# Hybrid attention layer with dilated-window heads and index-selected latent-KV heads

A Trainium2 kernel in raw Bass, and a series of changes to it. Each change is traced through the code, then its result is given.

The kernel projects a normalised 1024-row input chunk by chunk, runs eight heads under a dilated-window mask and eight heads over keys chosen by an indexer, gates both branches, and applies the output projection, the residual and a final norm. The sync queue loads weight rows, the scalar engine multiplies each by its gain and `w_high` rounds it, the Pool's `w_low` forms the remainder, and PE multiplies with both parts. Projections run as chunks of four tile pairs with eight weight steps each; `evac` takes each finished pair out of PSUM, and index transposes and scores are spread over the steps by `IDX_STEPS`. Transposes share a small ring of PSUM banks described by `USES`, with `s_fa` and `s_fv` counting the banks that scalar and vector have released. Hand-placed semaphores order the engines, so each engine's queue order and each wait's count decide whether the run ends.

## The inputs

The reference program's inputs, by name, type and shape:

~~~text
x: float32 [1, 1024, 1024]
positions: int32 [1, 1024]
norm_in_gain: float32 [1, 1024]
w_in: float32 [1, 1024, 3524]
kv_norm_gain: float32 [1, 128]
w_uk: float32 [1, 128, 64]
w_uv: float32 [1, 8, 128, 64]
idx_k_norm_gain: float32 [1, 64]
branch_norm_gain_a: float32 [1, 512]
branch_norm_gain_b: float32 [1, 512]
w_out: float32 [1, 1024, 1024]
final_norm_gain: float32 [1024]
~~~

## The kernel

This version passes the check below. Parts that the changes do not touch are left out, as marked.

~~~python
import math
import numpy as np
import concourse.bass as bass
from concourse import mybir
from contextlib import ExitStack
F32 = mybir.dt.float32
F32R = mybir.dt.float32r
BF16 = mybir.dt.bfloat16
I32 = mybir.dt.int32
U8 = mybir.dt.uint8
ALU = mybir.AluOpType
ACT = mybir.ActivationFunctionType
P = 128
SEQ = 1024
D = 1024
HD = 64
HA = HB = 8
WIDTH = HA * HD
ROT, HALF = HD // 4, HD // 8
IH = 4
LAT = 128
TOPK = min(256, SEQ // 4)
EPS = 1e-6
THETA = 500000.0
PATTERNS = ((128, 1), (512, 4), (2048, 16))
SPLITS = (WIDTH, WIDTH, WIDTH, WIDTH, WIDTH, LAT, WIDTH, IH * HD, HD, IH)
OFF = [0]
# ... lines 28 to 30 left out
T = SEQ // P
KT = D // P
SCALE = HD ** -0.5
BIG = 1e30
FILL = -3e38
IDXW = IH * HD + HD + IH + LAT
CH_IDX, CH_QA, CH_KA, CH_VA, CH_QB, CH_ZA, CH_ZB, CH_OUT0, CH_OUT1 = range(9)
NIN = 7
CHUNK_COL = {CH_QA: QA0, CH_KA: KA0, CH_VA: VA0, CH_QB: QB0, CH_ZA: ZA0, CH_ZB: ZB0}
CHUNK_W = [IDXW] + [512] * 8
CI_IQ, CI_IK, CI_IW, CI_CKV = 0, IH * HD, IH * HD + HD, IH * HD + HD + IH
NSTAGE = 3
SPILL = 4
SEL = range(TOPK // P, T)
NSEL = len(SEL)
SOFF = {}
# ... lines 47 to 50 left out
STOT = _o
IDX_GROUPS = [(t, k0, min(512, (t + 1) * P - k0)) for t in SEL for k0 in range(0, (t + 1) * P, 512)]
TORD = (7, 0, 6, 1, 5, 2, 4, 3)
HEADS = HA + HB
UNITS = [(head, t) for head in range(HEADS) for t in TORD]
NU = len(UNITS)
TIE_PARTS = 6
TIE_AT = {3 + 5 * n // 3: n for n in range(TIE_PARTS * NSEL)}
LAG_T, LAG_V = 3, 4
SM_SLOTS, PT_SLOTS = 4, 3
PT_PARTS = [[(b, min(4, t + 1 - b)) for b in range(0, t + 1, 4)] for _, t in UNITS]
def prep_names(head):
    return [("q", head, g) for g in range(2)] + [("k", head, g) for g in range(2) if head < HA]
def side_uses(i):
    if i >= NU:
        return []
    head, j = divmod(i, T)
    names = []
    if head == 0 and j < 2:
        names.append(("kbt", j))
    if head + 1 < HEADS and 2 <= j < 2 + len(prep_names(head + 1)):
        names.append(prep_names(head + 1)[j - 2])
    if head < HA and j == 6:
        names.append(("vb", head))
    if head >= HA and j == 6:
        names.append(("ya", head - HA))
    return names
IDX_STEPS = {(CH_QA, 1, 3): [("ckv", 0), ("ik", 0), ("ckv", 1), ("ik", 1), ("iq", SEL[0])]}
for _i, (_t, _k0, _w) in enumerate(IDX_GROUPS):
    for _h in range(IH):
        _at = (CH_QA * 4 + 1) * KT + 6 + (IH * _i + _h) // 3
        _names = IDX_STEPS.setdefault((_at // (4 * KT), _at // KT % 4, _at % KT), [])
        if _h == 0 and _k0 == 0 and _t + 1 in SEL:
            _names.append(("iq", _t + 1))
        _names.append(("score", _i, _h))
IDX_STEPS[CH_VA, 0, 3] = [("kb",)]
X_STEPS = {(p, k): 2 * p + 2 + n for p in range(T // 2 - 1) for n, k in enumerate((1, 4) if p else (3, 6))}
IDX_TILES = ((0, T - 4), (T - 4, T - 2), (T - 2, T))
def transpose_uses():
    uses = [(("rows",), "V")]
    for t in range(T):
        uses += [(("x", t, g), "V") for g in range(2)]
    for key in sorted(IDX_STEPS):
        uses += [(n, "A" if n[0] in ("ckv", "kb") else "V") for n in IDX_STEPS[key] if n[0] != "score"]
    uses += [(n, "V") for n in prep_names(0)]
    for i in range(NU + LAG_T):
        uses += [(n, "A" if n[0] == "vb" else "V") for n in side_uses(i)]
        if i >= LAG_T:
            u = i - LAG_T
            uses += [(("p", u, n), "A" if part == (0, 4) else "V") for n, part in enumerate(PT_PARTS[u])]
    uses += [(("yb", t), "V") for t in range(T)]
    return uses
USES = transpose_uses()
USE_AT = {name: n for n, (name, _) in enumerate(USES)}
def bank_ring():
    banks, before, last = [], [], {}
    first, end = USE_AT[("q", 0, 0)], USE_AT[("yb", 0)]
    for n in range(len(USES)):
        ring = (1, 6, 5) if first <= n < end else (1, 6)
        bank = ring[(n - first) % len(ring)]
        banks.append(bank)
        before.append(last.get(bank))
        last[bank] = n
    return banks, before
USE_BANK, USE_BEFORE = bank_ring()
def freed(n):
    return sum(e == "A" for _, e in USES[:n + 1]), sum(e == "V" for _, e in USES[:n + 1])
def rounded(n):
    return sum(e == "V" and name[0] not in ("p", "rows") for name, e in USES[:n + 1])
def hybrid_layer(nc, x, positions, norm_in_gain, w_in, kv_norm_gain, w_uk, w_uv, idx_k_norm_gain,
                 branch_norm_gain_a, branch_norm_gain_b, w_out, final_norm_gain, out):
    ctx = ExitStack()
    base = (nc.sbuf_base + 63) // 64 * 64
    limit = nc.sbuf_usable_end
    K = 1024
    def at(name, shape, dt, offset):
        size = int(np.prod(shape[1:])) * mybir.dt.size(dt)
        assert base + offset + size <= limit, (name, base + offset + size, limit)
        return nc.alloc_sbuf_tensor_at(name, shape, dt, offset=base + offset)
    cursor = [0]
    def sb(name, shape, dt=F32):
        o = cursor[0]
        cursor[0] += (int(np.prod(shape[1:])) * mybir.dt.size(dt) + 31) // 32 * 32
        return at(name, shape, dt, o)
    def sem(name):
        return ctx.enter_context(nc.semaphore(name))
    with ctx:
# ... lines 138 to 154 left out
        rs_o = sb("rs_o", [P, T])
        iw = sb("iw", [P, T, IH])
        shift = sb("shift", [P, NU])
        denom = sb("denom", [P, HEADS, T])
# ... lines 159 to 168 left out
        ginT = sb("ginT", [P, KT])
        gyT = sb("gyT", [P, KT])
        ropeA = sb("ropeA", [P, HA, ROT])
        ropeB = sb("ropeB", [P, HA, ROT])
        o = (cursor[0] + 63) // 64 * 64
        whi = at("whi", [P, KT, 512], F32R, o)
        wlo = at("wlo", [P, KT, 512], F32R, o + 16 * K)
        wraw = at("wraw", [P, NSTAGE, 512], F32, o + 32 * K)
        R = o + (32 + 2 * NSTAGE) * K
        uhi = at("uhi", [P, KT, SEQ], F32R, R)
# ... lines 179 to 186 left out
        Q = R + 64 * K
        xraw = at("xraw", [P, T, D], F32, Q)
        qa = at("qa", [P, T, WIDTH], F32, Q)
        ka = at("ka", [P, T, WIDTH], F32, Q + 16 * K)
        qb = at("qb", [P, T, WIDTH], F32, Q + 16 * K)
        S = Q + 32 * K
# ... lines 193 to 202 left out
        V = S + 21 * K
# ... lines 204 to 210 left out
        W = V + 24 * K
        iqst = at("iqst", [P, 2, IH * P], F32R, W)
        posr = at("posr", [T, P], I32, W)
        posf = at("posf", [T, P], F32, W + 512)
        ang = at("ang", [P, T, HALF], F32, W + K)
# ... lines 216 to 227 left out
        spill = at("spill", [P, SPILL, 512], F32, W + 4352)
        za_in = at("za_in", [P, 2, 512], F32, W + 4352)
        zb_in = at("zb_in", [P, 2, T, HD], F32, W + 4352 + 4 * K)
        ysq = at("ysq", [P, 2, 512], BF16, W + 4352 + 8 * K)
        yhi = [at("yhi_a", [P, KT // 2, SEQ], F32R, V), at("yhi_b", [P, KT // 2, SEQ], F32R, R + 32 * K)]
        ylo = [at("ylo_a", [P, KT // 2, SEQ], F32R, R + 16 * K), at("ylo_b", [P, KT // 2, SEQ], F32R, R + 48 * K)]
        whi1 = at("whi1", [P, KT, 512], F32R, R)
        wlo1 = at("wlo1", [P, KT, 512], F32R, V + 16 * K)
        kdup = at("kdup", [P, 2, T, 2, HD], F32, W + 4352)
        wfirst = [at("wfirst0", [P, KT // 2, 512], F32, V + 16 * K),
                  at("wfirst1", [P, KT // 2, 512], F32, W + 4352)]
        psum = ctx.enter_context(nc.psum_tensor("psum", [P, 8, 512], F32))
        PROJ_BANKS = ((0, 7), (4, 5))
        OBANK = (0, 7)
        OUT_BANKS = ((4, 5), (2, 3), (0, 7))
        q_dram = nc.dram_tensor("qb_spill", [T, P, WIDTH], F32, kind="Internal").ap()
        z_dram = [nc.dram_tensor(f"z{b}_spill", [T, P, WIDTH], F32, kind="Internal").ap() for b in range(2)]
        s_x = [sem(f"x_in{t}") for t in range(T)]
        s_rows = sem("gain_and_positions_in")
        s_small = sem("small_in")
        s_wf = [sem(f"w_first{k}_in") for k in range(KT)]
        s_w = [sem(f"w_in{n}") for n in range(NSTAGE)]
        s_wg = sem("w_times_gain")
        s_whi = sem("w_rounded")
        s_wsplit = sem("w_split")
        s_wused = sem("w_used")
        s_const = sem("constants")
        s_ss = sem("x_squares")
        s_mean = sem("x_means")
        s_rs = sem("x_rstd")
        s_tr = sem("transposed")
        s_hi = sem("rounded_part")
        s_fa = sem("freed_by_act")
        s_fv = sem("freed_by_dve")
        s_proj = sem("projected")
        s_pev = sem("projection_out")
        s_rope = sem("roped")
# ... lines 265 to 306 left out
        def w_landing(n):
            c, k = divmod(n, KT)
            if c == 0:
                return wfirst[k // (KT // 2)][:, k % (KT // 2), 0:IDXW], s_wf[k], 32
            m = n - KT
            return wraw[:, m % NSTAGE, :], s_w[m % NSTAGE], 16 * (m // NSTAGE + 1)
        def tbank(name, lanes=slice(0, P)):
            return psum[lanes, USE_BANK[USE_AT[name]], :]
        def mask_of(head, t):
            n = (t + 1) * P
            if head < HA:
                return strip[:, SEQ - n:SEQ]
            if t in SOFF:
                return score[:, SOFF[t]:SOFF[t] + n]
            return causal[:, TOPK - n:TOPK]
        def w_split(c):
            return (whi1, wlo1) if c == CH_OUT1 else (whi, wlo)
        def proj_bank(c, t):
            return psum[:, PROJ_BANKS[((c * T + t) // 2) % 2][t % 2], 0:CHUNK_W[c]]
        @block.sync
        def _(sp):
            def load_w(g):
                c, k = divmod(g, KT)
                if g >= KT + NSTAGE:
                    sp.wait_ge(s_wsplit, g - NSTAGE + 1)
                dst, sw, _ = w_landing(g)
                rows = slice(k * P, (k + 1) * P)
                if c == CH_IDX:
                    sp.dma_start(dst[:, 0:CI_CKV], w_in[0, rows, IQ0:D_IN]).then_inc(sw, 16)
                    sp.dma_start(dst[:, CI_CKV:IDXW], w_in[0, rows, CKV0:CKV0 + LAT]).then_inc(sw, 16)
                elif c < NIN:
                    sp.dma_start(dst, w_in[0, rows, CHUNK_COL[c]:CHUNK_COL[c] + 512]).then_inc(sw, 16)
                else:
                    sp.dma_start(dst, w_out[0, rows, (c - NIN) * 512:(c - NIN + 1) * 512]).then_inc(sw, 16)
            sp.dma_start(ginr[:, :], norm_in_gain.rearrange("o (t p) -> (o t) p", p=P)).then_inc(s_rows, 16)
            for b, gain in enumerate((branch_norm_gain_a, branch_norm_gain_b)):
                sp.dma_start(gyr[b * KT // 2:(b + 1) * KT // 2, :],
                             gain.rearrange("o (t p) -> (o t) p", p=P)).then_inc(s_rows, 16)
            sp.dma_start(posr[:, :], positions.rearrange("o (t p) -> (o t) p", p=P)).then_inc(s_rows, 16)
            for k in range(KT):
                load_w(k)
            sp.wait_ge(s_x[T - 3], 16)
            sp.dma_start(g_kv[:, :], kv_norm_gain.to_broadcast([P, LAT])).then_inc(s_small, 16)
            sp.dma_start(g_ik[:, :], idx_k_norm_gain.to_broadcast([P, HD])).then_inc(s_small, 16)
            sp.dma_start(uk[:, :], w_uk[0]).then_inc(s_small, 16)
            sp.dma_start(uv[:, :, :], w_uv[0].rearrange("h c d -> c h d")).then_inc(s_small, 16)
            def store_spill(c, t):
                n = (c - CH_QB) * T + t
                if c == CH_QB:
                    sp.wait_ge(s_rope, 2 * T + t + 1)
                    dst = q_dram
                else:
                    sp.wait_ge(s_pev, c * T + t + 1)
                    dst = z_dram[c - CH_ZA]
                sp.dma_start(dst[t], spill[:, n % SPILL, :]).then_inc(s_spill[n % SPILL], 16)
            for c in range(NIN):
                for k in range(NSTAGE):
                    load_w((c + 1) * KT + k)
                for t in range(6 if c >= CH_QB else 0):
                    store_spill(c, t)
                for k in range(NSTAGE, KT):
                    load_w((c + 1) * KT + k)
                for t in range(6, T if c >= CH_QB else 0):
                    store_spill(c, t)
# ... lines 371 to 374 left out
            def load_za(t):
                if t >= 2:
                    sp.wait_ge(s_ya, t - 1)
                sp.dma_start(za_in[:, t % 2, :], z_dram[0][t]).then_inc(s_za[t % 2], 16)
            def load_zb(m):
                if m >= 2:
                    sp.wait_ge(s_yb, m - 1)
                sp.dma_start(zb_in[:, m % 2, :, :], z_dram[1][:, :, m * HD:(m + 1) * HD]
                             .rearrange("t p d -> p t d")).then_inc(s_zb[m % 2], 16)
            for m in range(HB):
                load_za(m)
                load_zb(m)
            for k in range(NSTAGE):
                load_w(CH_OUT1 * KT + k)
            xt = x[0].rearrange("(t p) n -> p t n", p=P)
            def load_residual(c, n):
                sp.dma_start(hres[c][:, 2 * n:2 * n + 2, :], xt[:, 2 * n:2 * n + 2, c * 512:(c + 1) * 512])\
                    .then_inc(s_xr[c][n], 16)
# ... lines 393 to 398 left out
            for n in range(T // 2):
                load_residual(0, n)
            for k in range(NSTAGE, KT):
                load_w(CH_OUT1 * KT + k)
            for t in range(T):
                sp.wait_ge(s_res, 2 * t + 2)
# ... lines 405 to 409 left out
        def _(pool):
# ... lines 411 to 426 left out
            g.iota(dist[:, :], pattern=[[-1, SEQ]], base=(T - 1) * P, channel_multiplier=1).then_inc(s_const, 1)
            def w_low(n):
                c, k = divmod(n, KT)
                pool.wait_ge(s_whi, n + 1)
                raw, hi = w_landing(n)[0], w_split(c)[0][:, k, 0:CHUNK_W[c]].bitcast(F32)
                g.tensor_tensor(w_split(c)[1][:, k, 0:CHUNK_W[c]], raw, hi, ALU.subtract).then_inc(s_wsplit, 1)
            def lows(c):
                for k in range(KT):
                    w_low(c * KT + k)
            def rstd(dst, src):
                return g.tensor_tensor(dst, src, neg_half[:, 0:src.shape[1]], ALU.pow)
            steps = [0]
            def rope(v, t, heads, done):
                shape = [P, heads, ROT]
                c = cosd[:, t, :, :].rearrange("p a b -> p (a b)").unsqueeze(1).to_broadcast(shape)
                s = sind[:, t, :, :].rearrange("p a b -> p (a b)").unsqueeze(1).to_broadcast(shape)
                g.tensor_tensor(ropeA[:, 0:heads, :], v[:, :, 0:ROT], c, ALU.mult).then_inc(s_ropei, 1)
                g.tensor_tensor(ropeB[:, 0:heads, :], v[:, :, 0:ROT], s, ALU.mult).then_inc(s_ropei, 1)
                pool.wait_ge(s_ropei, steps[0] + 2)
                g.tensor_tensor(v[:, :, 0:HALF], ropeA[:, 0:heads, 0:HALF], ropeB[:, 0:heads, HALF:ROT],
                                ALU.subtract).then_inc(s_ropei, 1)
                g.tensor_tensor(v[:, :, HALF:ROT], ropeA[:, 0:heads, HALF:ROT], ropeB[:, 0:heads, 0:HALF],
                                ALU.add).then_inc(done[0], 1)
                steps[0] += 3
                done[1] += 1
                pool.wait_ge(s_ropei, steps[0])
                pool.wait_ge(done[0], done[1])
            lows(CH_IDX)
            for t in range(T):
                pool.wait_ge(s_mean, t + 1)
                rstd(rs[:, t:t + 1], ms[:, t:t + 1]).then_inc(s_rs, 1)
            def double(head):
                if head == 1:
                    for n in range(SPILL):
                        pool.wait_ge(s_spill[n], 16 * 3 * T // SPILL)
                if head >= 2:
                    pool.wait_ge(s_tr, USE_AT[("k", head - 2, 1)] + 1)
                src = ka[:, :, head * HD:(head + 1) * HD].unsqueeze(2).to_broadcast([P, T, 2, HD])
                g.tensor_copy(kdup[:, head % 2] if head else kdup0[:, :, :, :], src).then_inc(s_kd, 1)
            roped, roped_i, roped_kb = [s_rope, 0], [s_roi, 0], [s_kbr, 0]
            def rope_tile(c, t):
                pool.wait_ge(s_pev, c * T + t + 1)
                v = {CH_QA: qa[:, t, :], CH_KA: ka[:, t, :], CH_QB: spill[:, t % SPILL, :]}[c]
                rope(v.rearrange("p (h d) -> p h d", d=HD), t, HA, roped)
            pool.wait_ge(s_sin, 4)
            for n, (t0, t1) in enumerate(IDX_TILES):
                for k in range(*((0, 0), (0, NSTAGE), (NSTAGE, KT))[n]):
                    w_low(CH_QA * KT + k)
                pool.wait_ge(s_mi, n + 1)
                g.tensor_tensor(*(m[:, :].rearrange("p (j t) -> p j t", t=T)[:, :, t0:t1]
                                  for m in (rs_i, ms_i, neg_half)), ALU.pow).then_inc(s_ri, 1)
                for t in range(t0, t1):
                    pool.wait_ge(s_ni, t + 1)
                    rope(proji[:, t, 0:CI_IW].rearrange("p (h d) -> p h d", d=HD), t, IH + 1, roped_i)
            for c in range(CH_QA, NIN):
                turned = c in (CH_QA, CH_KA, CH_QB)
                for t in range(6 if turned else 0):
                    rope_tile(c, t)
                for k in range(KT):
                    w_low((c + 1) * KT + k)
                    if c == CH_QA and k == 4:
                        for t in SEL:
                            last = max(i for i, grp in enumerate(IDX_GROUPS) if grp[0] == t)
                            pool.wait_ge(s_isum, IH * (last + 1))
                            d = score[:, SOFF[t] + t * P:SOFF[t] + (t + 1) * P]
                            g.affine_select(out=d, in_=d, compare_op=ALU.is_ge, fill=FILL, base=0,
                                            pattern=[[-1, P]], channel_multiplier=1).then_inc(s_ifill, 1)
                for t in range(6, T if turned else 0):
                    rope_tile(c, t)
                if c == CH_VA:
                    pool.wait_ge(s_fa, freed(USE_AT[("kb",)])[0])
                    for t in range(T):
                        rope(kb[:, t, :, :], t, 2, roped_kb)
                    double(0)
            for head in range(1, HA):
                double(head)
            pool.wait_ge(s_on, HA)
            for t in range(T):
                pool.wait_ge(s_za[t % 2], 16 * (t // 2 + 1))
                g.tensor_tensor(qa[:, t, :], qa[:, t, :], za_in[:, t % 2, :], ALU.mult).then_inc(s_ya, 1)
            def y_rstd(n, cols, squares):
                pool.wait_ge(s_yss, squares)
                m = ms_y[:, cols]
                g.tensor_scalar(m, m, 1.0 / WIDTH, EPS, ALU.mult, ALU.add).then_inc(s_ym, 1)
                pool.wait_ge(s_ym, n + 1)
                rstd(rs_y[:, cols], m).then_inc(s_yr, 1)
            y_rstd(0, slice(0, T), T)
            for t in range(T):
                y_rstd(t + 1, slice(T + t, T + t + 1), T + t + 1)
                w_low(CH_OUT1 * KT + t)
            for t in range(T):
                pool.wait_ge(s_hm, t + 1)
                rstd(rs_o[:, t:t + 1], ms_o[:, T + t:T + t + 1]).then_inc(s_hr, 1)
        @block.scalar
        def _(act):
            a = nc.scalar
            def w_high(n):
                c, k = divmod(n, KT)
                raw, landed, count = w_landing(n)
                act.wait_ge(landed, count)
                gain = (ginT if c < NIN else gyT)[:, k:k + 1]
                a.activation(raw, raw, ACT.Copy, scale=gain).then_inc(s_wg, 1)
                act.wait_ge(s_wg, n + 1)
                if c == CH_OUT1:
# ... lines 531 to 537 left out
            def part_high(name, dst):
                act.wait_ge(s_tr, USE_AT[name] + 1)
                a.activation(dst, tbank(name, slice(0, dst.shape[0])), ACT.Copy).then_inc(s_hi, 1)
            def bank_copy(name, dst):
                act.wait_ge(s_tr, USE_AT[name] + 1)
                a.activation(dst, tbank(name)[:, 0:dst.free_size()], ACT.Copy).then_inc(s_fa, 1)
            def squares(t):
                if t >= 2:
                    act.wait_ge(s_ss, t - 1)
                a.activation(xsq[:, t % 2, :], xraw[:, t, :], ACT.Square, accum_out=ms[:, t:t + 1])\
                    .then_inc(s_ss, 1)
            def x_load(t):
                act.dma_start(xraw[:, t, :], x[0, t * P:(t + 1) * P, :]).then_inc(s_x[t], 16)
            def x_high(t):
                for gg in range(2):
                    part_high(("x", t, gg), uhi[:, 4 * gg:4 * gg + 4, t * P:(t + 1) * P])
            x_load(0)
            x_load(1)
            act.wait_ge(s_fv, freed(USE_AT[("rows",)])[1])
            for t in range(2):
                w_high(2 * t)
                x_high(t)
                w_high(2 * t + 1)
            for k in range(4, KT):
                w_high(k)
                x_load(k - 2)
            x_load(6)
            x_load(7)
            squares(0)
            squares(1)
# ... lines 568 to 571 left out
            def evac(c, t):
                act.wait_ge(s_proj, c * T + t + 1)
                fn, n = ACT.Copy, (c - CH_QB) * T + t
                if c == CH_IDX:
                    act.wait_ge(s_rs, t + 1)
                    dst = proji[:, t, :]
                elif c in (CH_QA, CH_KA):
                    dst = (qa if c == CH_QA else ka)[:, t, :]
                elif c == CH_VA:
                    act.wait_ge(s_isum, IH * len(IDX_GROUPS))
                    dst = va[:, t, :]
                else:
                    if n >= SPILL:
                        act.wait_ge(s_spill[n % SPILL], 16 * (n // SPILL))
                    dst = spill[:, n % SPILL, :]
                    fn = ACT.Copy if c == CH_QB else ACT.Silu
                a.activation(dst, proj_bank(c, t), fn, scale=rs[:, t:t + 1]).then_inc(s_pev, 1)
            def idx_step(name):
                if name[0] == "ckv":
                    bank_copy(name, ckvT[:, name[1] * 512:(name[1] + 1) * 512])
                elif name[0] == "kb":
                    act.wait_ge(s_tr, USE_AT[name] + 1)
                    src = tbank(name).rearrange("p (t d) -> p t d", d=HD).unsqueeze(2).to_broadcast([P, T, 2, HD])
                    a.activation(kb[:, :, :, :], src, ACT.Copy).then_inc(s_fa, 1)
                elif name[0] == "ik":
                    part_high(name, ikhi[:, name[1] * 512:(name[1] + 1) * 512])
                elif name[0] == "iq":
                    t = name[1]
                    if t - 2 in SEL:
                        last = max(i for i, grp in enumerate(IDX_GROUPS) if grp[0] == t - 2)
                        act.wait_ge(s_isc, IH * (last + 1))
                    part_high(name, iqst[0:HD, t % 2, :])
                else:
                    n, w = IH * name[1] + name[2], IDX_GROUPS[name[1]][2]
                    act.wait_ge(s_isc, n + 1)
                    if n >= 4:
                        act.wait_ge(s_isum, n - 3)
                    a.activation(relu[:, n % 4, 0:w], psum[:, 2 + n % 2, 0:w], ACT.Relu).then_inc(s_rel, 1)
            for c in range(NIN):
                for p in range(4):
                    for k in range(KT):
                        if k == KT - 1:
                            evac(c, 2 * p)
                            evac(c, 2 * p + 1)
                        if c == 0 and (p, k) in X_STEPS:
                            x_high(X_STEPS[p, k])
                            squares(X_STEPS[p, k])
                        if p == 3:
                            w_high((c + 1) * KT + k)
                        for name in IDX_STEPS.get((c, p, k), ()):
                            idx_step(name)
            def side(name):
                kind, head = name[0], name[1]
                if kind == "vb":
                    bank_copy(name, vb[:, head, :])
                    return
                if kind == "kbt":
                    part_high(name, kbhi[:, head * 512:(head + 1) * 512])
                    return
                if kind == "ya":
                    part_high(name, yhi[0][:, :, head * P:(head + 1) * P])
                    return
                cols = slice(name[2] * 512, (name[2] + 1) * 512)
                if head >= 2:
                    act.wait_ge(s_sc, T * (head - 1))
                part_high(name, qst[0:HD, head % 2, cols] if kind == "q" else khi[:, head % 2, cols])
            def y_squares(b, t):
                n = b * T + t
                if b == 0:
                    act.wait_ge(s_ya, t + 1)
                if n >= 2:
                    act.wait_ge(s_yss, n - 1)
                a.activation(ysq[:, n % 2, :], (qa if b == 0 else qb)[:, t, :], ACT.Square,
                             accum_out=ms_y[:, n:n + 1]).then_inc(s_yss, 1)
            for name in prep_names(0):
                side(name)
            for i in range(NU + LAG_T):
                for name in side_uses(i):
                    side(name)
                if i >= LAG_T:
                    u = i - LAG_T
                    for n, (b, nb) in enumerate(PT_PARTS[u]):
                        if USES[USE_AT[("p", u, n)]][1] == "A":
                            if u >= PT_SLOTS:
                                act.wait_ge(s_pv, u - PT_SLOTS + 1)
                            bank_copy(("p", u, n), pt[:, u % PT_SLOTS, b * P:(b + nb) * P])
                if i < NU:
# ... lines 659 to 661 left out
                    a.activation(v, v, ACT.Exp, bias=shift[:, i:i + 1], scale=-1.0,
                                 accum_out=denom[:, head, t:t + 1]).then_inc(s_ex, 1)
                    if head >= HA and i % T == T - 1:
                        y_squares(0, head - HA)
            def yb_high(t):
                part_high(("yb", t), yhi[1][:, :, t * P:(t + 1) * P])
# ... lines 668 to 683 left out
        def _(pe):
            te = nc.tensor
            def bank_free(name):
                before = USE_BEFORE[USE_AT[name]]
                if before is not None:
                    by_act, by_dve = freed(before)
                    if by_act:
                        pe.wait_ge(s_fa, by_act)
                    if by_dve:
                        pe.wait_ge(s_fv, by_dve)
            def turn(name, tiles):
                bank_free(name)
                b = tbank(name)
                for j, v in enumerate(tiles):
                    ins = te.matmul(b[0:v.shape[1], j * P:(j + 1) * P], v, ident[:, :], start=True, stop=True,
                                    is_transpose=True)
                ins.then_inc(s_tr, 1)
            def both(v):
                return v.rearrange("p a d -> p (a d)")
            def x_turn(t):
                pe.wait_ge(s_x[t], 16)
                for gg in range(2):
                    turn(("x", t, gg), [xraw[:, t, (4 * gg + j) * P:(4 * gg + j + 1) * P] for j in range(4)])
            def pair(c, p, src_ready):
                q = c * 4 + p
# ... lines 709 to 809 left out
            def p_turn(u):
                pe.wait_ge(s_ex, u + 1)
                for n, (b, nb) in enumerate(PT_PARTS[u]):
                    turn(("p", u, n), [sm[:, u % SM_SLOTS, (b + j) * P:(b + j + 1) * P] for j in range(nb)])
            def values(u):
# ... lines 815 to 817 left out
                pe.wait_ge(s_fv, by_dve)
                if u % T == 0 and head >= 2:
                    pe.wait_ge(s_on, head - 1)
                v = va if head < HA else vb
                cols = slice(head % HA * HD, (head % HA + 1) * HD)
                dst = psum[:, OBANK[head % 2], t * HD:(t + 1) * HD]
                for b in range(t + 1):
# ... lines 825 to 827 left out
            pe.wait_ge(s_rope, 2 * T)
            for n, name in enumerate(prep_names(0)):
                if n == 2:
                    pe.wait_ge(s_pev, NIN * T)
# ... lines 832 to 841 left out
            def yb_turn(t):
                if t == 0:
                    pe.wait_ge(s_yb, HB)
                turn(("yb", t), [qb[:, t, j * P:(j + 1) * P] for j in range(4)])
            def out_part(n, b):
                c, t = CH_OUT0 + n // T, n % T
                hi, lo = w_split(c)
                if b == 0 and n == 0:
                    pe.wait_ge(s_fv, freed(USE_AT[("ya", T - 1)])[1])
                if b == 0 and n == 2:
                    pe.wait_ge(s_on, HEADS)
                if b == 0 and n >= 3:
                    pe.wait_ge(s_h, n - 2)
                if b == 1 and c == CH_OUT0:
                    pe.wait_ge(s_fv, freed(USE_AT[("yb", t)])[1])
                dst, cols = psum[:, OUT_BANKS[n % 3][b], :], slice(t * P, (t + 1) * P)
                for j in range(KT // 2):
                    k = b * KT // 2 + j
# ... lines 860 to 874 left out
            yb_turn(3)
            for n in range(2, 2 * T):
                if n + 1 < 2 * T:
                    out_part(n + 1, 0)
                out_part(n, 1)
                if n + 2 < T:
                    yb_turn(n + 2)
        @block.vector
        def _(dve):
            v = nc.vector
            n_steps = [0]
            def step(ins):
                n_steps[0] += 1
                ins.then_inc(s_v, 1)
                dve.wait_ge(s_v, n_steps[0])
            def part_low(name, dst, hi, lanes=slice(0, P)):
                dve.wait_ge(s_hi, rounded(USE_AT[name]))
                v.tensor_tensor(dst, tbank(name, lanes), hi.bitcast(F32), ALU.subtract).then_inc(s_fv, 1)
            dve.wait_ge(s_rows, 64)
            v.tensor_copy(posf[:, :], posr[:, :]).then_inc(s_posf, 1)
            dve.wait_ge(s_tr, USE_AT[("rows",)] + 1)
            v.tensor_copy(ginT[:, :], tbank(("rows",))[:, 0:T])
            v.tensor_copy(gyT[:, :], tbank(("rows",))[:, 2 * T:3 * T])
            v.tensor_copy(post[:, :], tbank(("rows",))[:, T:2 * T]).then_inc(s_fv, 1)
            def x_mean(t):
                dve.wait_ge(s_ss, t + 1)
                v.tensor_scalar(ms[:, t:t + 1], ms[:, t:t + 1], 1.0 / D, EPS, ALU.mult, ALU.add)\
                    .then_inc(s_mean, 1)
            def u_low(t):
                for gg in range(2):
                    cols = slice(t * P, (t + 1) * P)
                    part_low(("x", t, gg), ulo[:, 4 * gg:4 * gg + 4, cols], uhi[:, 4 * gg:4 * gg + 4, cols])
            def angles():
                flat = [P, T * HALF]
                dve.wait_ge(s_fv, freed(USE_AT[("rows",)])[1])
                dve.wait_ge(s_const, 3 + HALF)
                step(v.tensor_tensor(ang[:, :, :], post[:, :].unsqueeze(2).to_broadcast([P, T, HALF]),
                                     freq[:, :].unsqueeze(1).to_broadcast([P, T, HALF]), ALU.mult))
                step(v.tensor_scalar(turns[:, :, :], ang[:, :, :], 1.0 / (2 * math.pi), None, ALU.mult))
                step(v.tensor_copy(turni[:, :, :], turns[:, :, :]))
                step(v.tensor_copy(turns[:, :, :], turni[:, :, :]))
# ... lines 916 to 927 left out
            def strip_pattern(n):
                window, dilation = PATTERNS[n]
                step(v.tensor_scalar(resid[:, :], dist[:, :], dilation - 1, None, ALU.bitwise_and))
                step(v.tensor_scalar(hit[:, :], resid[:, :], 0.0, None, ALU.is_equal))
                if n == 0:
                    step(v.scalar_tensor_tensor(mult[:, :], dist[:, :], float(window), hit[:, :],
                                                ALU.is_le, ALU.mult))
                else:
                    step(v.scalar_tensor_tensor(hit[:, :], dist[:, :], float(window), hit[:, :],
                                                ALU.is_le, ALU.mult))
                    step(v.tensor_tensor(mult[:, :], mult[:, :], hit[:, :], ALU.add))
            def strip_end():
                step(v.scalar_tensor_tensor(mult[:, :], dist[:, :], 0.0, mult[:, :], ALU.is_ge, ALU.mult))
                step(v.tensor_scalar(strip[:, :], mult[:, :], 0.0, -BIG, ALU.is_equal, ALU.mult))
                for m in range(2, len(PATTERNS) + 1):
                    step(v.tensor_scalar(hit[:, :], mult[:, :], float(m), math.log(m) / SCALE,
                                         ALU.is_equal, ALU.mult))
                    step(v.tensor_tensor(strip[:, :], strip[:, :], hit[:, :], ALU.add))
# ... lines 946 to 951 left out
            for p in range(T // 2 - 1):
# ... lines 953 to 956 left out
                if p < 2:
                    strip_pattern(p)
            for n, (t0, t1) in enumerate(IDX_TILES):
                if n == 2:
                    strip_pattern(2)
                    strip_end()
                for t in range(t0, t1):
                    dve.wait_ge(s_pev, t + 1)
                    for j, (c0, c1) in enumerate(((CI_CKV, IDXW), (CI_IK, CI_IW))):
                        col = proji[:, t, c0:c1]
                        step(v.tensor_tensor_reduce(out=junk[:, 0:c1 - c0], in0=col, in1=col, scale=1.0,
                                                    scalar=0.0, op0=ALU.mult, op1=ALU.add,
                                                    accum_out=ms_i[:, j * T + t:j * T + t + 1]))
                m = ms_i[:, t0:t1]
                v.tensor_scalar(m, m, 1.0 / LAT, EPS, ALU.mult, ALU.add)
                m = ms_i[:, T + t0:T + t1]
                v.tensor_scalar(m, m, 1.0 / HD, EPS, ALU.mult, ALU.add).then_inc(s_mi, 1)
                dve.wait_ge(s_ri, n + 1)
                if n == 0:
                    dve.wait_ge(s_small, 64)
                for t in range(t0, t1):
                    ckv, ik = proji[:, t, CI_CKV:IDXW], proji[:, t, CI_IK:CI_IW]
                    v.scalar_tensor_tensor(ckv, ckv, rs_i[:, t:t + 1], g_kv[:, :], ALU.mult, ALU.mult)
                    v.scalar_tensor_tensor(ik, ik, rs_i[:, T + t:T + t + 1], g_ik[:, :], ALU.mult, ALU.mult)\
                        .then_inc(s_ni, 1)
            step(v.tensor_scalar(iw[:, :, :], proji[:, :, CI_IW:CI_CKV], IH ** -0.5 * HD ** -0.5, None, ALU.mult))
            dve.wait_ge(s_roi, T)
            v.tensor_copy(ikdup[:, :, :, :], proji[:, :, CI_IK:CI_IW].unsqueeze(2).to_broadcast([P, T, 2, HD]))\
                .then_inc(s_ikd, 1)
            for key in sorted(IDX_STEPS):
                for name in IDX_STEPS[key]:
                    if name[0] == "ik":
                        cols = slice(name[1] * 512, (name[1] + 1) * 512)
                        part_low(name, iklo[:, cols], ikhi[:, cols])
                    elif name[0] == "iq":
                        q = iqst[:, name[1] % 2, :]
                        part_low(name, q[HD:P], q[0:HD], slice(0, HD))
                    elif name[0] == "score":
                        _, i, h = name
                        t, k0, w = IDX_GROUPS[i]
                        n = IH * i + h
                        dst = score[:, SOFF[t] + k0:SOFF[t] + k0 + w]
                        dve.wait_ge(s_rel, n + 1)
# ... lines 1000 to 1005 left out
            dve.wait_ge(s_ifill, NSEL)
            def rows(t):
                return slice(SOFF[t], SOFF[t] + (t + 1) * P)
            def count(op, threshold):
                for j, t in enumerate(SEL):
                    ins = v.tensor_scalar(hits[:, rows(t)], score[:, rows(t)], threshold(j), None, op, ALU.add,
                                          accum_out=cnt[:, j:j + 1])
                return ins
            def candf(j):
                return cand[:, j:j + 1].bitcast(F32)
# ... lines 1016 to 1061 left out
            def y_low(name, b, t):
                cols = slice(t * P, (t + 1) * P)
                part_low(name, ylo[b][:, :, cols], yhi[b][:, :, cols])
# ... lines 1065 to 1081 left out
            def mask(i):
                head, t = UNITS[i]
                n = (t + 1) * P
                dve.wait_ge(s_sc, i + 1)
                if i >= SM_SLOTS:
                    dve.wait_ge(s_tr, USE_AT[("p", i - SM_SLOTS, len(PT_PARTS[i - SM_SLOTS]) - 1)] + 1)
                b = 2 + 2 * (i % 2)
                src = psum[:, b:b + 2, :].rearrange("p a b -> p (a b)")[:, 0:n]
                v.tensor_tensor_reduce(out=sm[:, i % SM_SLOTS, 0:n], in0=src, in1=mask_of(head, t), scale=-SCALE,
                                       scalar=3e38, op0=ALU.add, op1=ALU.min,
                                       accum_out=shift[:, i:i + 1]).then_inc(s_mk, 1)
# ... lines 1093 to 1128 left out
            def residual(n):
                c, t = divmod(n, T)
                dve.wait_ge(s_proj, NIN * T + n + 1)
                if t % 2 == 0:
                    dve.wait_ge(s_xr[c][t // 2], 16)
                if c == 0:
                    dve.wait_ge(s_yr, t + 2)
                d = hres[c][:, t, :]
                part_a, part_b = (psum[:, bank, :] for bank in OUT_BANKS[n % 3])
                v.scalar_tensor_tensor(d, part_a, rs_y[:, t:t + 1], d, ALU.mult, ALU.add).then_inc(s_h0, 1)
                dve.wait_ge(s_h0, n + 1)
                v.scalar_tensor_tensor(d, part_b, rs_y[:, T + t:T + t + 1], d, ALU.mult, ALU.add).then_inc(s_h, 1)
# ... lines 1141 to 1158 left out
_INS = ["x", "positions", "norm_in_gain", "w_in", "kv_norm_gain", "w_uk", "w_uv", "idx_k_norm_gain",
        "branch_norm_gain_a", "branch_norm_gain_b", "w_out", "final_norm_gain"]
def kernel(**inputs):
# ... lines 1162 to 1167 left out
    for name in _INS:
        a = _np.ascontiguousarray(inputs[name])
        arrays[f"in_{name}"] = a
        args.append(nc.dram_tensor(f"in_{name}", a.shape, _mybir.dt.from_np(a.dtype), kind="ExternalInput").ap())
    args.append(nc.dram_tensor("out", (1, SEQ, D), F32, kind="ExternalOutput").ap())
# ... lines 1173 to 1176 left out
~~~

## The check

Each version is built for the chip and then run in the instruction-level simulator with its race detector on. The run must end, and the outputs must be finite and agree with the reference within bounds. A version can fail by a data race (a PSUM bank conflict among them), a semaphore race, a deadlock, NaN or inf, wrong values, a read of memory that it has not written, or a refusal by the build. The simulator fills memory that was never written with NaN and refuses most reads of bytes that still belong to an earlier tile.

## Change 1, to the kernel above

~~~diff
--- before.py
+++ after.py
@@ -78,7 +78,7 @@
 IDX_STEPS = {(CH_QA, 1, 3): [("ckv", 0), ("ik", 0), ("ckv", 1), ("ik", 1), ("iq", SEL[0])]}
 for _i, (_t, _k0, _w) in enumerate(IDX_GROUPS):
     for _h in range(IH):
-        _at = (CH_QA * 4 + 1) * KT + 6 + (IH * _i + _h) // 3
+        _at = (CH_QA * 4 + 1) * KT + 6 + (IH * _i + _h) // 2
         _names = IDX_STEPS.setdefault((_at // (4 * KT), _at // KT % 4, _at % KT), [])
         if _h == 0 and _k0 == 0 and _t + 1 in SEL:
             _names.append(("iq", _t + 1))
@@ -116,7 +116,7 @@
 def freed(n):
     return sum(e == "A" for _, e in USES[:n + 1]), sum(e == "V" for _, e in USES[:n + 1])
 def rounded(n):
-    return sum(e == "V" and name[0] not in ("p", "rows") for name, e in USES[:n + 1])
+    return sum(e == "V" and name[0] not in ("p", "rows", "gains") for name, e in USES[:n + 1])
 def hybrid_layer(nc, x, positions, norm_in_gain, w_in, kv_norm_gain, w_uk, w_uv, idx_k_norm_gain,
                  branch_norm_gain_a, branch_norm_gain_b, w_out, final_norm_gain, out):
     ctx = ExitStack()
@@ -243,6 +243,7 @@
         q_dram = nc.dram_tensor("qb_spill", [T, P, WIDTH], F32, kind="Internal").ap()
         z_dram = [nc.dram_tensor(f"z{b}_spill", [T, P, WIDTH], F32, kind="Internal").ap() for b in range(2)]
         s_x = [sem(f"x_in{t}") for t in range(T)]
+        s_gains = sem("branch_gains_in")
         s_rows = sem("gain_and_positions_in")
         s_small = sem("small_in")
         s_wf = [sem(f"w_first{k}_in") for k in range(KT)]
@@ -484,7 +485,7 @@
                     rope_tile(c, t)
                 for k in range(KT):
                     w_low((c + 1) * KT + k)
-                    if c == CH_QA and k == 4:
+                    if c == CH_QA and k == KT - 1:
                         for t in SEL:
                             last = max(i for i, grp in enumerate(IDX_GROUPS) if grp[0] == t)
                             pool.wait_ge(s_isum, IH * (last + 1))
@@ -610,7 +611,7 @@
             for c in range(NIN):
                 for p in range(4):
                     for k in range(KT):
-                        if k == KT - 1:
+                        if k == (KT - 2 if p == 3 and c > CH_QA else KT - 1):
                             evac(c, 2 * p)
                             evac(c, 2 * p + 1)
                         if c == 0 and (p, k) in X_STEPS:
~~~

The change issues index scores two per step instead of three, moves the `affine_select` fill behind the last `w_low` of its loop, evacuates each later chunk's last pair one step earlier, and adds `s_gains`. Two things are to be checked: whether the Pool's `s_isum` wait holds back no `s_wsplit` that the remaining scores need, and whether `s_proj` for that pair needs no `w_high` queued behind the earlier `evac`.

`IDX_GROUPS` has 10 entries, hence 40 scores. At two per step they occupy steps 46 to 65, (1, 1, 6) through (2, 0, 1), and scores 36 to 39 fall in pair 0 of `CH_KA`, whose weights are 16 to 23. The Pool now issues `w_low` 16 to 23 before it waits for `s_isum` 40. Behind that wait stand `rope_tile` calls and the splits from 24 on, which belong to `CH_VA`. A step's two scores use banks 2 and 3, emptied by the `relu` of the step before, so at `KT - 1` the needed `relu` is queued ahead of `evac`.

For `c > CH_QA` and `p == 3`, `s_proj` needs chunk `c`'s eight weights, which `w_high` rounded one chunk earlier. Within that chunk, behind the earlier `evac` stand only the next chunk's weights 6 and 7. `IDX_STEPS` has no key there, and `X_STEPS` acts only at `c == 0`. The `s_spill` waits concern tiles 2 and 3, which sync stores in its first six.

`s_gains` has no user and `USES` has no "gains" entry, so `rounded` is unchanged.

Verdict: it passes the check.

Result: the version passed the check.

## Change 2, on top of change 1

This one passes the check and is taken as given; later changes start from it.

~~~diff
--- before.py
+++ after.py
@@ -116,7 +116,7 @@
 def freed(n):
     return sum(e == "A" for _, e in USES[:n + 1]), sum(e == "V" for _, e in USES[:n + 1])
 def rounded(n):
-    return sum(e == "V" and name[0] not in ("p", "rows", "gains") for name, e in USES[:n + 1])
+    return sum(e == "V" and name[0] not in ("p", "rows") for name, e in USES[:n + 1])
 def hybrid_layer(nc, x, positions, norm_in_gain, w_in, kv_norm_gain, w_uk, w_uv, idx_k_norm_gain,
                  branch_norm_gain_a, branch_norm_gain_b, w_out, final_norm_gain, out):
     ctx = ExitStack()
@@ -243,7 +243,6 @@
         q_dram = nc.dram_tensor("qb_spill", [T, P, WIDTH], F32, kind="Internal").ap()
         z_dram = [nc.dram_tensor(f"z{b}_spill", [T, P, WIDTH], F32, kind="Internal").ap() for b in range(2)]
         s_x = [sem(f"x_in{t}") for t in range(T)]
-        s_gains = sem("branch_gains_in")
         s_rows = sem("gain_and_positions_in")
         s_small = sem("small_in")
         s_wf = [sem(f"w_first{k}_in") for k in range(KT)]
~~~

## Change 3, on top of change 2

~~~diff
--- before.py
+++ after.py
@@ -890,11 +890,10 @@
             def part_low(name, dst, hi, lanes=slice(0, P)):
                 dve.wait_ge(s_hi, rounded(USE_AT[name]))
                 v.tensor_tensor(dst, tbank(name, lanes), hi.bitcast(F32), ALU.subtract).then_inc(s_fv, 1)
-            dve.wait_ge(s_rows, 64)
+            dve.wait_ge(s_rows, 32)
             v.tensor_copy(posf[:, :], posr[:, :]).then_inc(s_posf, 1)
             dve.wait_ge(s_tr, USE_AT[("rows",)] + 1)
             v.tensor_copy(ginT[:, :], tbank(("rows",))[:, 0:T])
-            v.tensor_copy(gyT[:, :], tbank(("rows",))[:, 2 * T:3 * T])
             v.tensor_copy(post[:, :], tbank(("rows",))[:, T:2 * T]).then_inc(s_fv, 1)
             def x_mean(t):
                 dve.wait_ge(s_ss, t + 1)
~~~

The change lowers the vector engine's first wait on `s_rows` from 64 to 32 and deletes the copy of the transposed branch gains into `gyT`. Two things are to be checked: whether `s_rows` at 32 guarantees that `posr` has landed before it is copied to `posf`, and whether `gyT` holds the branch gains when `w_high` reads it as `scale` for the output chunks.

Four DMAs on the sync queue increment `s_rows` by 16 each: `ginr`, the two halves of `gyr`, and `posr` last, 64 in all. The vector engine's first instruction, `v.tensor_copy(posf[:, :], posr[:, :])`, now stands behind `dve.wait_ge(s_rows, 32)`. The Trainium skill's page "DMA: Bandwidth & Descriptors" says that DMAs sharing a semaphore fill each other's counts, and that completion is not FIFO per issuing engine. `ginr` and the first half of `gyr` alone supply 16 + 16 = 32. The wait then passes with no byte of `posr` required to have landed, and no other printed line names `posr` as a destination. The copy reads memory that nothing has written.

`gyT` is a second fault. The deleted copy was its only printed write, while `w_high` takes `gyT` as `gain` for `c >= NIN` and passes it as `scale`. That read comes first with weight 56, issued at chunk 6, `p == 3`. The copy of `posr` opens the vector engine's program, so it is met long before.

Verdict: it reads memory that it has not written, or goes out of bounds.

Result: the version read memory that it had not written, or went out of bounds.

~~~text
RuntimeError: Attempt to read data for sbuf tensor posr_119 (id: 76) accessed memory that's uninitialized
~~~

## Change 4, on top of change 2

~~~diff
--- before.py
+++ after.py
@@ -243,6 +243,7 @@
         q_dram = nc.dram_tensor("qb_spill", [T, P, WIDTH], F32, kind="Internal").ap()
         z_dram = [nc.dram_tensor(f"z{b}_spill", [T, P, WIDTH], F32, kind="Internal").ap() for b in range(2)]
         s_x = [sem(f"x_in{t}") for t in range(T)]
+        s_gains = sem("branch_gains_in")
         s_rows = sem("gain_and_positions_in")
         s_small = sem("small_in")
         s_wf = [sem(f"w_first{k}_in") for k in range(KT)]
@@ -338,14 +339,19 @@
                     sp.dma_start(dst, w_in[0, rows, CHUNK_COL[c]:CHUNK_COL[c] + 512]).then_inc(sw, 16)
                 else:
                     sp.dma_start(dst, w_out[0, rows, (c - NIN) * 512:(c - NIN + 1) * 512]).then_inc(sw, 16)
+            def x_load(t):
+                sp.dma_start(xraw[:, t, :], x[0, t * P:(t + 1) * P, :]).then_inc(s_x[t], 16)
             sp.dma_start(ginr[:, :], norm_in_gain.rearrange("o (t p) -> (o t) p", p=P)).then_inc(s_rows, 16)
+            sp.dma_start(posr[:, :], positions.rearrange("o (t p) -> (o t) p", p=P)).then_inc(s_rows, 16)
+            for k in range(KT):
+                if k in (0, 1, 4, 6):
+                    x_load((0, 1, 4, 6).index(k))
+                load_w(k)
+            for t in range(4, T):
+                x_load(t)
             for b, gain in enumerate((branch_norm_gain_a, branch_norm_gain_b)):
                 sp.dma_start(gyr[b * KT // 2:(b + 1) * KT // 2, :],
-                             gain.rearrange("o (t p) -> (o t) p", p=P)).then_inc(s_rows, 16)
-            sp.dma_start(posr[:, :], positions.rearrange("o (t p) -> (o t) p", p=P)).then_inc(s_rows, 16)
-            for k in range(KT):
-                load_w(k)
-            sp.wait_ge(s_x[T - 3], 16)
+                             gain.rearrange("o (t p) -> (o t) p", p=P)).then_inc(s_gains, 16)
             sp.dma_start(g_kv[:, :], kv_norm_gain.to_broadcast([P, LAT])).then_inc(s_small, 16)
             sp.dma_start(g_ik[:, :], idx_k_norm_gain.to_broadcast([P, HD])).then_inc(s_small, 16)
             sp.dma_start(uk[:, :], w_uk[0]).then_inc(s_small, 16)
@@ -469,12 +475,11 @@
                 v = {CH_QA: qa[:, t, :], CH_KA: ka[:, t, :], CH_QB: spill[:, t % SPILL, :]}[c]
                 rope(v.rearrange("p (h d) -> p h d", d=HD), t, HA, roped)
             pool.wait_ge(s_sin, 4)
-            for n, (t0, t1) in enumerate(IDX_TILES):
-                for k in range(*((0, 0), (0, NSTAGE), (NSTAGE, KT))[n]):
-                    w_low(CH_QA * KT + k)
+            def idx_rstd(n):
                 pool.wait_ge(s_mi, n + 1)
-                g.tensor_tensor(*(m[:, :].rearrange("p (j t) -> p j t", t=T)[:, :, t0:t1]
+                g.tensor_tensor(*(m[:, :].rearrange("p (j t) -> p j t", t=T)[:, :, slice(*IDX_TILES[n])]
                                   for m in (rs_i, ms_i, neg_half)), ALU.pow).then_inc(s_ri, 1)
+            def idx_rope(t0, t1):
                 for t in range(t0, t1):
                     pool.wait_ge(s_ni, t + 1)
                     rope(proji[:, t, 0:CI_IW].rearrange("p (h d) -> p h d", d=HD), t, IH + 1, roped_i)
~~~

The change issues loads of `xraw` from the sync queue, moves the branch-gain loads later and onto a new `s_gains`, and turns the Pool's index loop into `idx_rstd` and `idx_rope`. Two things are to be checked: whether the DMAs still incrementing `s_rows` reach every count waited for, and whether the Pool still issues all the `s_ri`, `s_roi` and `CH_QA` `s_wsplit` increments that others wait for.

Only `ginr` and `posr` still increment `s_rows`, so it ends at 32, and `dve.wait_ge(s_rows, 64)` can never pass. On the Pool, `idx_rstd` and `idx_rope` are defined and the diff adds no call of either. The removed loop's `w_low` for weights 8 to 15 goes too, so `s_ri` stays at 0 and those splits are never made. Both places would leave engines waiting for good, but a fault met earlier lies elsewhere.

The sync queue now has its own `x_load`, while the scalar engine keeps `act.dma_start(xraw[:, t, :], ...)` with its calls for every tile. `xraw[:, 0, :]` is therefore written by two DMAs, one from each queue, both adding 16 to `s_x[0]`. Scalar issues its `x_load(0)` before its first printed wait; sync issues its own third, after `ginr` and `posr`, also with no wait. The Trainium skill's DMA page says that only a waited completion semaphore orders two DMAs. These two unordered writes to the same bytes start while the other faults are still just waiting. The shared count also lets `pe.wait_ge(s_x[t], 16)` pass on a mixture of two partial loads.

Verdict: it fails with a data race.

Result: the version failed with a data race.

~~~text
RaceCondition: Single-core race (core 0)
WRITE(xraw_96) without proper synchronization with prior op WRITE(xraw_96) that updates x_in0 to 16, but this WRITE only waited on x_in0 >= 0. Both are SDMA packets (numbered per (queue, engine) ring, over the whole run, in the order their producers registered them): prior is packets on HWDGE queue of Activation (qActDynamicHW) engines 0,1,2,3,4,5,6,7,8,9,10,11,12,13,14,15 (#0 on engine 0); current is packets on HWDGE queue of SP (qSPDynamicHW) engines 0,1,2,3,4,5,6,7,8,9,10,11,12,13,14,15 (#2 on engine 0): different DMA queues, and nothing but a waited semaphore orders packets across queues.  [cut]
[cut]
~~~
